# A change to a kernel

A Trainium2 kernel in Tile. Each change is traced through the code before it is run; then its result is given, and at the end why.

## The inputs

From the reference program:

~~~python
D_MODEL = 1024
BATCH = 1
SEQ = 256
DEPTH = 2
PLE_DIM = 256
HEAD_DIM = 64
DIFF_HEADS = 4
DSA_HEADS = 8
IDX_HEADS = 8
IDX_DIM = 64
TOPK_MAX = 256
N_GROUPS = 4
EXPERTS_PER_GROUP = 8
TOP_K_IN_GROUP = 2
D_EXPERT = 256
ROPE_THETA = 500000.0
ROT_DIM = HEAD_DIM // 4
Q_BLOCK = 128
LN_EPS = 1e-5
NEG_INF = -1e30
ALPHA = (2 * DEPTH) ** 0.25
BETA = (8 * DEPTH) ** -0.25
DIFF_WIDTH = DIFF_HEADS * 2 * HEAD_DIM
DSA_WIDTH = DSA_HEADS * HEAD_DIM
SPLIT_SIZES = (DIFF_WIDTH, DIFF_WIDTH, DIFF_WIDTH, DSA_WIDTH, DSA_WIDTH, DSA_WIDTH,
               IDX_HEADS * IDX_DIM, IDX_DIM, IDX_HEADS, D_MODEL, D_MODEL)
W_IN_COLS = sum(SPLIT_SIZES)
kernel_name = 'hybrid_diffattn_dsa_hiermoe_deepnorm'
_drawn_inputs = setup_inputs
def setup_inputs(seed: int = 0) -> dict:
    key = jax.random.key(seed)
    ks = jax.random.split(key, 24)
    L, D = DEPTH, D_MODEL
    G, E, F = N_GROUPS, EXPERTS_PER_GROUP, D_EXPERT
    nrm = lambda k, shape, scale: jax.random.normal(k, shape, jnp.float32) * scale
    return {
        'x': nrm(ks[0], (BATCH, SEQ, D), 1.0),
        'p': nrm(ks[1], (L, BATCH, SEQ, PLE_DIM), 1.0),
        'positions': jnp.broadcast_to(jnp.arange(SEQ, dtype=jnp.int32), (BATCH, SEQ)),
        'w_in': nrm(ks[2], (L, D, W_IN_COLS), D ** -0.5),
        'diff_lambda': nrm(ks[3], (L, 4, HEAD_DIM), 0.1),
        'diff_subln_g': 1.0 + nrm(ks[4], (L, 2 * HEAD_DIM), 0.01),
        'w_branch_diff': nrm(ks[5], (L, DIFF_WIDTH, D), DIFF_WIDTH ** -0.5),
        'w_branch_dsa': nrm(ks[6], (L, DSA_WIDTH, D), DSA_WIDTH ** -0.5),
        'w_out': nrm(ks[7], (L, D, D), BETA * D ** -0.5),
        'ln1_g': 1.0 + nrm(ks[8], (L, D), 0.01),
        'ln1_b': nrm(ks[9], (L, D), 0.01),
        'w_route_group': nrm(ks[10], (L, D, G), D ** -0.5),
        'b_route_group': nrm(ks[11], (L, G), 0.01),
        'w_route_expert': nrm(ks[12], (L, D, G * E), D ** -0.5),
        'b_route_expert': nrm(ks[13], (L, G * E), 0.01),
        'w_exp_gate': nrm(ks[14], (L, G, E, D, F), D ** -0.5),
        'w_exp_up': nrm(ks[15], (L, G, E, D, F), D ** -0.5),
        'w_exp_down': nrm(ks[16], (L, G, E, F, D), BETA * F ** -0.5),
        'w_ple': nrm(ks[17], (L, PLE_DIM, D), BETA * PLE_DIM ** -0.5),
        'w_ple_gate': nrm(ks[18], (L, D, D), D ** -0.5),
        'ln2_g': 1.0 + nrm(ks[19], (L, D), 0.01),
        'ln2_b': nrm(ks[20], (L, D), 0.01),
    }
def setup_inputs(seed=0):
    import zlib
    import numpy as np
    out = dict(_drawn_inputs(seed))
    spreads = {}
    factors = {'diff_lambda': 3.643,
     'diff_subln_g': 8.0,
     'ln1_g': 3.157,
     'ln1_b': 2.774,
     'b_route_group': 5.384,
     'b_route_expert': 6.103,
     'ln2_g': 3.479,
     'ln2_b': 3.238}
    for name, (base, spread) in spreads.items():
        noise = np.random.default_rng([zlib.crc32(name.encode()), seed]).standard_normal(out[name].shape)
        drawn = base * np.exp(spread * noise) if base else spread * noise
        out[name] = __import__('jax').numpy.asarray(drawn.astype(out[name].dtype))
    for name, factor in factors.items():
        out[name] = (out[name] * factor).astype(out[name].dtype)
    return out
~~~

## The kernel

This version passes the check below. Parts that the changes do not touch are left out, as marked.

~~~python
import math
from contextlib import ExitStack
import numpy as np
import concourse.bass as bass
import concourse.tile as tile
from concourse import mybir
from concourse.bass import ds
from concourse._compat import with_exitstack
F32 = mybir.dt.float32
F32R = mybir.dt.float32r
BF16 = mybir.dt.bfloat16
F16 = mybir.dt.float16
I32 = mybir.dt.int32
AF = mybir.ActivationFunctionType
OP = mybir.AluOpType
AX = mybir.AxisListType
PSUM = bass.MemoryType.PSUM
D = 1024
S = 256
DEPTH = 2
P = 128
KT = D // P
TT = S // P
HD = 64
ROT = 16
HALF = 8
THETA = 500000.0
TOPK = 64
NG, EPG = 4, 8
NE = NG * EPG
FE = 256
PLE = 256
EPS = 1e-5
NEG = -1e30
GONE = -3e38
TAKEN = -3.2e38
ALPHA = (2 * DEPTH) ** 0.25
FAR = 1000.0
NFIX = 6
NBIG = 12
SEC = ["iq", "sq", "sk", "sv", "dq", "dk", "dv", "ga0", "ga1", "gb0", "gb1"]
N_IN = 4 * len(SEC)
O_BR = N_IN
O_OUT = O_BR + 8
O_PLE = O_OUT + 8
O_PLG = O_PLE + 2
O_EXP = O_PLG + 8
N_SLOT = O_EXP + 6 * NE
class Arena:
    def __init__(self, n):
        self.n, self.clock, self.low = n, 0, n
        self.free_at = {b: b - n for b in range(n)}
    def take(self, load, young):
        assert self.free_at, "the arena is full"
        order = sorted(self.free_at, key=self.free_at.get)
        b = order[0] if load else order[max(0, len(order) - 1 - young)]
        del self.free_at[b]
        self.low = min(self.low, len(self.free_at))
        return b
    def give(self, b):
        self.clock += 1
        assert b not in self.free_at
        self.free_at[b] = self.clock
@with_exitstack
def tile_hybrid_trunk(ctx: ExitStack, tc: tile.TileContext, x_in, xT_in, pT_in, pos_in, ws, wik, wrt, lnv,
                      brt, lamv, sublnv, out, places=47, t2b=4, young=4, gsb=1, hTb=1, silb=2, nring=5, early=(4, 5, 6), nahead=4, apart=8, npre=36, wA=1, wB=1, wC=1, wD=1, wE=3, inorder=2, e0=3, e1=3,  nearly_=0, peng_=1, ifat=10, im=0, df=0, dh=15, nol=0, diag=1, rpool='0000', lastemb=1, lastat=6, pre_if=(4,5), npair=6, fh=False, fg=0, order=(0,1,2,6,3,7,4,8,5,9,10), engs=None, nemb=1, nwarm=9, nfine=2, nah=4, o1=False, o2=False, o3=True, o4=True, order2=True, pa=2, pb=7, f1=True):
    nc = tc.nc
    V, A, G = nc.vector, nc.scalar, nc.gpsimd
    class Tensor:
        last = None
        def matmul(self, *a, **k):
            self.last = nc.tensor.matmul(*a, **k)
        def transpose(self, *a, **k):
            self.last = nc.tensor.transpose(*a, **k)
    PE = Tensor()
    def behind(*instructions):
        c = ExitStack()
        for i in instructions:
            if i is not None:
                c.enter_context(tc.issue_after(i.ins))
        return c
    def in_turn():
        return tc.issue_after(PE.last.ins)
    cp = ctx.enter_context(tc.tile_pool(name="cp", bufs=1))
    wk = ctx.enter_context(tc.tile_pool(name="wk", bufs=2))
    ps = ctx.enter_context(tc.tile_pool(name="ps", bufs=4, space=PSUM))
    cnt = [0]
    def nm(s):
        cnt[0] += 1
        return f"{s}_{cnt[0]}"
    def acc():
        return ps.tile([P, 512], F32, tag="acc", bufs=4, name=nm("acc"))
    def bank():
        return ps.tile([P, 512], F32, tag="mm", bufs=4, name=nm("mm"))
    def wt(shape, dt, tag, bufs):
        return wk.tile(shape, dt, tag=tag, bufs=bufs, name=nm(tag))
    arena = Arena(places)
    class Held:
        def __init__(self, shape, dt=F32, load=False, place=None):
            self.b = arena.take(load, young) if place is None else place
            self.t = wk.tile([P, 1024], dt, tag=f"a{self.b}", bufs=1, name=nm("a"))
            if len(shape) == 2:
                names = "a b"
                self.v = self.t[:, :shape[0] * shape[1]].rearrange("p (a b) -> p a b", a=shape[0])
            else:
                self.v = self.t[:, :shape[0]]
        def free(self):
            arena.give(self.b)
    class Gathered:
        def __init__(self, held=True):
            self.h = Held([KT, P]) if held else None
            self.half = [self.h.v[:, 4 * i:4 * i + 4, :] if held else t2([P, 4, P]) for i in range(2)]
        def free(self):
            if self.h:
                self.h.free()
    def free(*hs):
        for h in hs:
            h.free()
    def load(l, i, shape):
        r = Held(shape, load=True)
        nc.sync.dma_start(r.t, ws[l, i])
        return r
    class Split:
        def __init__(self, nb):
            self.hi = [Held([4, S], F32R) for _ in range(nb // 4)]
            self.lo = [Held([4, S], F32R) for _ in range(nb // 4)]
        def get(self, k, t):
            ts = slice(t * P, (t + 1) * P)
            return self.hi[k // 4].v[:, k % 4, ts], self.lo[k // 4].v[:, k % 4, ts]
        def put(self, q, t, src):
            ts = slice(t * P, (t + 1) * P)
            split(self.hi[q].v[:, :, ts], self.lo[q].v[:, :, ts], src)
        def free(self):
            free(*self.hi, *self.lo)
    def t2(shape, dt=F32):
        return wt(shape, dt, "t2", t2b)
    def cuts(shape):
        t, at = t2(shape), [0]
        def cut(*shape, rows=P):
            n = math.prod(shape)
            c = t[:rows, at[0]:at[0] + n]
            at[0] += n
            assert at[0] <= 512
            names = "abc"[:len(shape)]
            return c.rearrange(f"p ({' '.join(names)}) -> p {' '.join(names)}", **dict(zip(names, shape)))
        return cut
    def bcast_load(src, offset, n, t):
        nc.sync.dma_start(t, bass.AP(tensor=src.tensor, offset=src.offset + offset, ap=[[0, P], [1, n]]))
    copied = [None, None]
    def split(hi, lo, src, eng=V):
        copied[0] = A.activation(hi, src, AF.Copy)
        copied[1] = eng.tensor_tensor(lo, src, hi, op=OP.subtract)
    if nwarm:
        z = t2([P, 512], BF16)
        V.memset(z, 0.0)
        b = bank()
        for _ in range(nwarm):
            PE.matmul(b, z[:, :P], z, start=True, stop=True)
        A.activation(wt([P, TT, 1], F32, "rs", 1)[:, 0], z[:, :1], AF.Sin)
    xT = Split(KT)
    ahead, ready = [], []
    nearly, peng = nearly_, peng_
    x0 = [Held([4, S]) for _ in range(2)]
    for k in range(0, KT, 2):
        w = Held([2, 512], load=True)
        ahead.append(w)
        step = 1 if k < nfine else 2
        for i in range(0, 2, step):
            c = slice(k % 4 + i, k % 4 + i + step)
            xv = x0[k // 4].v[:, c, :]
            nc.sync.dma_start(xv, xT_in[:, k + i:k + i + step, :])
            nc.sync.dma_start(w.t[:, i * 512:(i + step) * 512], ws[0, k // 2, :, i * 512:(i + step) * 512])
            split(xT.hi[k // 4].v[:, c, :], xT.lo[k // 4].v[:, c, :], xv)
    free(*x0)
    x = None
    identr = cp.tile([P, P], F32R, name="identr")
    ident = identr.bitcast(F32)
    identb = cp.tile([P, P], BF16, name="identb")
    trib = cp.tile([P, P], BF16, name="trib")
    onesb = cp.tile([P, P], BF16, name="onesb")
    cmb = cp.tile([P, S], BF16, name="cmb")
    iom = cp.tile([P, P], F16, name="iom")
    kbon = cp.tile([P, NE], F32, name="kbon")
    few = cp.tile([P, 8], F32, name="few")
    kid, mhalf, nlams = few[:, 0:2], few[:, 2:6], few[:, 6:6 + DEPTH]
    cs = cp.tile([P, TT, HALF], F32, name="cs")
    sn = cp.tile([P, TT, HALF], F32, name="sn")
    def causal(t):
        return cmb[:, P * (TT - 1 - t):]
    def constants():
        cut = cuts([P, 512])
# ... lines 192 to 201 left out
        V.tensor_scalar(cmb, jpf, float(P), NEG, op0=OP.is_gt, op1=OP.mult)
        G.iota(iom, pattern=[[1, P]], base=-int(FAR), channel_multiplier=0, allow_small_or_imprecise_dtypes=True)
        G.iota(kbon, pattern=[[-1, NE]], base=NE - 1, channel_multiplier=0, allow_small_or_imprecise_dtypes=True)
        V.tensor_scalar(kbon[:, :NFIX], kbon[:, :NFIX], 1.0e6, None, op0=OP.add)
        G.iota(kid[:, 0:1], pattern=[[0, 1]], base=0, channel_multiplier=1, allow_small_or_imprecise_dtypes=True)
        V.tensor_scalar(kid[:, 1:2], kid[:, 0:1], float(NFIX), 1.0e6, op0=OP.is_lt, op1=OP.mult)
        V.tensor_tensor(kid[:, 1:2], kid[:, 1:2], kid[:, 0:1], op=OP.subtract)
# ... lines 209 to 229 left out
        PIF = 3.14159250259
# ... lines 231 to 238 left out
    def factors(lv):
        cut = cuts([P, 512])
        lp, le = cut(DEPTH, 2, HD), cut(DEPTH, 2)
        lvv = lv.v.rearrange("p (l a b d) -> p l a b d", l=DEPTH, a=2, b=2)
        for l in range(DEPTH):
            V.tensor_tensor(lp[:, l], lvv[:, l, :, 0, :], lvv[:, l, :, 1, :], op=OP.mult)
        lv.free()
        V.tensor_reduce(le, lp, axis=AX.X, op=OP.add)
        A.activation(le, le, AF.Exp)
        V.tensor_tensor(nlams, le[:, :, 1], le[:, :, 0], op=OP.subtract)
        for l in range(DEPTH):
            V.tensor_scalar(nlams[:, l:l + 1], nlams[:, l:l + 1], -(0.8 - 0.6 * math.exp(-0.3 * l)), None, op0=OP.add)
    def mm3(o, xs, wh, wl, start, stop):
        PE.matmul(o, xs[0], wh, start=start, stop=False)
        PE.matmul(o, xs[0], wl, start=False, stop=False)
        PE.matmul(o, xs[1], wh, start=False, stop=stop)
    def parts(w, ring=None, eng=V, old=False):
        if ring:
            ring.append(ring.pop(0))
        r = Held([2, 512], F32R, load=old, place=ring[-1] if ring else None)
        split(r.v[:, 0, :], r.v[:, 1, :], w, eng)
        return r
    def proj(l, first, nk, xs, apart=0, ahead=(), ready=()):
        o = [acc() for _ in range(TT)]
        late = []
        def mm(t, kt, w):
            mm3(o[t], xs.get(kt, t), w.v[:, 0, :], w.v[:, 1, :], kt == 0, kt == nk - 1)
        for s in range(nk // 2):
            if not ready:
                r = ahead[s] if s < len(ahead) else load(l, first + s, [2, 512])
            for kt in (2 * s, 2 * s + 1):
                if ready:
                    w = ready[kt]
                elif kt < nk - apart or not ring:
                    w = parts(r.v[:, kt % 2, :], ring if kt < nk - apart else None)
                else:
                    w = parts(r.v[:, kt % 2, :], [ring.pop(0)])
                mm(0, kt, w)
                if kt < nk - apart:
                    mm(1, kt, w)
                else:
                    late.append((kt, w))
            if not ready:
# ... lines 282 to 286 left out
    def small_T(o, xs, kt, wh, wl):
        hi, lo = xs.hi[kt // 4].v[:, kt % 4, :], xs.lo[kt // 4].v[:, kt % 4, :]
        PE.matmul(o, wh, hi, start=kt == 0, stop=False)
        PE.matmul(o, wl, hi, start=False, stop=False)
        PE.matmul(o, wh, lo, start=False, stop=kt == KT - 1)
    def transpose4(src, xs, q, t):
        b = bank()
        for j in range(4):
            PE.transpose(b[:, j * P:(j + 1) * P], src[:, j * P:(j + 1) * P], ident)
        xs.put(q, t, b.rearrange("p (j q) -> p j q", j=4))
    def wide(i, l):
        r = Held([D])
        nc.sync.dma_start(r.v[0:1], lnv[l, i:i + 1])
        G.partition_broadcast(r.v, r.v[0:1])
        return r
    def halves(x):
        return [[x[t].v[:, h * 512:(h + 1) * 512] for h in range(2)] for t in range(TT)]
    class Norm:
        def __init__(self, z, y, g, b, done, resid=None):
            self.z, self.y, self.g, self.b, self.done, self.resid = z, y, g, b, done, resid
            self.st = wt([P, TT, 2, 6], F32, "st", 1)
            self.mv = wt([P, TT, 2], F32, "mv", 1)
            self.rs = wt([P, TT, 1], F32, "rs", 1)
        def stats(self, t):
            for h in range(2):
                if self.resid:
                    self.resid(t, h)
                V.bn_stats(self.st[:, t, h, :], self.z[t][h])
            V.bn_aggr(self.mv[:, t, :], self.st[:, t])
            V.tensor_scalar(self.rs[:, t], self.mv[:, t, 1:2], EPS, None, op0=OP.add)
            return G.tensor_tensor(self.rs[:, t], self.rs[:, t], mhalf[:, :1], op=OP.pow)
        def apply(self, t, ordered=False):
            i = None
            for h in range(2):
                c = slice(h * 512, (h + 1) * 512)
                y = self.y[t].v[:, c]
                with behind(i if ordered else None):
                    V.scalar_tensor_tensor(y, self.z[t][h], self.mv[:, t, 0:1], self.g[:, c], op0=OP.subtract, op1=OP.mult)
                i = V.scalar_tensor_tensor(y, y, self.rs[:, t], self.b[:, c], op0=OP.mult, op1=OP.add)
                self.done(t, h)
            return i
    def rope(q, nh, E):
        cb = cs[:, :, None, :].to_broadcast([P, TT, nh, HALF])
        sb = sn[:, :, None, :].to_broadcast([P, TT, nh, HALF])
        qa, qb = q[:, :, :, 0:HALF], q[:, :, :, HALF:ROT]
        r = t2([P, 4, TT, 8, HALF])
        E.tensor_tensor(r[:, 0, :, :nh], qa, cb, op=OP.mult)
        E.tensor_tensor(r[:, 1, :, :nh], qb, sb, op=OP.mult)
        E.tensor_tensor(r[:, 2, :, :nh], qb, cb, op=OP.mult)
        E.tensor_tensor(r[:, 3, :, :nh], qa, sb, op=OP.mult)
        E.tensor_tensor(qa, r[:, 0, :, :nh], r[:, 1, :, :nh], op=OP.subtract)
        E.tensor_tensor(qb, r[:, 2, :, :nh], r[:, 3, :, :nh], op=OP.add)
    def heads_T(o, scale, late=False):
        q, qT = Held([TT, 512]), Held([4, S])
        for t in range(TT):
            A.activation(q.v[:, t, :], o[t], AF.Copy)
        rope(q.v.rearrange("p t (h d) -> p t h d", d=HD), 8, V)
        def turned_():
            for t in range(TT):
                b = bank()
                for j in range(4):
                    PE.transpose(b[:, j * P:(j + 1) * P], q.v[:, t, j * P:(j + 1) * P], ident)
                A.activation(qT.v[:, :, t * P:(t + 1) * P], b.rearrange("p (j q) -> p j q", j=4), AF.Copy, scale=scale)
            q.free()
        if late:
            qT.later = turned_
        else:
            turned_()
        return qT
    ctx2 = ExitStack()
    for l in range(DEPTH):
        nlam = nlams[:, l:l + 1]
        ring = [arena.take(True, young) for _ in range(nring)]
        o = proj(l, 0, KT, xT, KT if l else 0, ahead, ready)
        ahead, ready = [], []
        if l == 0:
            constants()
        iq = heads_T(o, 1.0)
        def index_key():
            ikw = Held([KT, 72], load=True)
            nc.sync.dma_start(ikw.v, wik[l])
            ikh, ikl = Held([KT, 72], F32R), Held([KT, 72], F32R)
# ... lines 369 to 388 left out
            A.activation(ikT, b[:, :S], AF.Copy)
        smask = wt([P, TT, S], BF16, "sil", silb)
        iw = wt([P, TT, 8], F32, "iw", 1)
        ikT = wt([P, S], F32, "hT", hTb)
        def index_mask(iq, t):
            nk = P * (t + 1)
            sc = t2([P, S])
            per = 512 // nk
            ts = slice(t * P, (t + 1) * P)
            first = True
            for h0 in range(0, 8, 2 * per):
                bb = [bank(), bank()]
                for i in range(per):
                    for s in range(2):
                        PE.matmul(bb[s][:, i * nk:(i + 1) * nk], iq.v[s * 64:(s + 1) * 64, h0 // 2 + i, ts],
                                  ikT[s * 64:(s + 1) * 64, :nk], start=True, stop=True)
                for s in range(2):
                    r = t2([P, 512])
                    A.activation(r, bb[s], AF.Relu, scale=float(HD ** -0.5))
                    for i in range(per):
                        h = h0 + 2 * i + s
                        V.scalar_tensor_tensor(sc[:, :nk], r[:, i * nk:(i + 1) * nk], iw[:, t, h:h + 1],
                                               causal(t) if first else sc[:, :nk], op0=OP.mult, op1=OP.add)
                        first = False
            m8 = wt([P, 8], F32, "m8", 2)
            for r in range(TOPK // 8):
# ... lines 415 to 418 left out
        def scores(qT, kT, t, j0, per, mask):
# ... lines 420 to 423 left out
            if n == nk:
                mk = mask[:, None, :].to_broadcast([P, per, nk])
                for s in range(2):
                    PE.matmul(bb[s].rearrange("p (a k) -> p a k", k=nk), identb, mk, start=True, stop=False)
            for i in range(per):
                for s in range(2):
                    PE.matmul(bb[s][:, i * nk:(i + 1) * nk], qT.v[s * 64:(s + 1) * 64, j0 + i, ts],
                              kT.v[s * 64:(s + 1) * 64, j0 + i, :nk], start=n < nk, stop=n == nk and i == per - 1)
                if n < nk:
                    for s in range(2):
                        PE.matmul(bb[s][:, (i + 1) * nk - n:(i + 1) * nk], identb, mask, start=False, stop=True)
            return bb
        def softmax_rows(b, per, nk, sums):
            mx = wt([P, 4], F32, "mx", 4)
            V.tensor_reduce(mx[:, :per], b.rearrange("p (a k) -> p a k", k=nk), axis=AX.X, op=OP.max, negate=True)
            e = t2([P, 512])
            for i in range(per):
                A.activation(e[:, i * nk:(i + 1) * nk], b[:, i * nk:(i + 1) * nk], AF.Exp, bias=mx[:, i:i + 1],
                             accum_out=sums[i])
            return e
        def keys_first(e, n):
            b = bank()
            for j in range(n):
                PE.transpose(b[:, j * P:(j + 1) * P], e[:, j * P:(j + 1) * P], ident)
            eT = t2([P, 512])
            A.activation(eT[:, :n * P], b[:, :n * P], AF.Copy)
            return eT
        def projected_values(o):
            r = Held([TT, 512])
            for t in range(TT):
                A.activation(r.v[:, t, :], o[t], AF.Copy)
            return r
# ... lines 456 to 478 left out
        def diff(dq, dk, dv, yaT, t):
# ... lines 480 to 485 left out
            for j0 in range(0, 4, per):
                bb = scores(dq, dk, t, j0, per, causal(t)[:, t * P:] if diag else causal(t))
                e0 = softmax_rows(bb[0], per, nk, [s0[:, j0 + i:j0 + i + 1] for i in range(per)])
                e1 = softmax_rows(bb[1], per, nk, [s1[:, j0 + i:j0 + i + 1] for i in range(per)])
                js = slice(j0, j0 + per)
                V.reciprocal(cf[:, js], s1[:, js])
                V.scalar_tensor_tensor(cf[:, js], cf[:, js], nlam, s0[:, js], op0=OP.mult, op1=OP.mult)
                for i in range(per):
                    c = slice(i * nk, (i + 1) * nk)
                    V.scalar_tensor_tensor(e0[:, c], e1[:, c], cf[:, j0 + i:j0 + i + 1], e0[:, c], op0=OP.mult,
                                           op1=OP.add)
                eT = keys_first(e0, 4)
                for i in range(per):
                    h = j0 + i
# ... lines 500 to 520 left out
        def gate(h, i):
            g = Held([TT, 512])
            o = proj(l, 28 + 8 * i + 4 * h, KT, xT)
            for t in range(TT):
                A.activation(g.v[:, t, :], o[t], AF.Sigmoid)
            return g
        qs = float(HD ** -0.5)
        index_key()
        def then(o, *qs):
            for q in qs:
                if hasattr(q, "later"):
                    with in_turn():
                        q.later()
            return o
        with behind(*(lasts if l and o4 else ())):
            o = proj(l, 4, KT, xT)
        sq = heads_T(o, qs, dh & 1)
        if im == 0: index_mask(iq, 0)
        if l == 0:
            lv = Held([DEPTH * 4 * HD])
            nc.sync.dma_start(lv.v, bass.AP(tensor=lamv.tensor, offset=lamv.offset, ap=[[0, P], [1, DEPTH * 4 * HD]]))
        sk = heads_T(then(proj(l, 8, KT, xT), sq), 1.0, dh & 2)
        if im >= 1: index_mask(iq, 0)
        if im <= 1: index_mask(iq, 1)
        sv = projected_values(then(proj(l, 12, KT, xT), sk))
        if im >= 2: index_mask(iq, 1)
        iq.free()
        dq = heads_T(proj(l, 16, KT, xT), qs, dh & 4)
        ybT = Split(4)
        if l == 0:
            with tc.issue_after(copied[0].ins):
                factors(lv)
        sparse(sq, sk, sv, ybT, 0)
        dk = heads_T(then(proj(l, 20, KT, xT), dq), 1.0, dh & 8)
        sparse(sq, sk, sv, ybT, 1)
        free(sq, sk, sv)
        dv = projected_values(then(proj(l, 24, KT, xT), dk))
        yaT = Split(4)
        gs = wt([P, TT, P], F32, "gs", gsb)
        sg, br = gs[:, 0, :], gs[:, 1, :36]
        bcast_load(brt, l * 36, 36, br)
        bcast_load(sublnv, l * P, P, sg)
        gates = [gate(0, 0)]
        later = [diff(dq, dk, dv, yaT, 0)]
# ... lines 565 to 567 left out
        pT = wt([P, 2, S], F32, "pT", 1)
        nc.sync.dma_start(pT, pT_in[l])
        if l == 0:
            x = [Held([D], load=True) for _ in range(TT)]
            for t in range(TT):
                nc.sync.dma_start(x[t].v, x_in[:, t, :])
# ... lines 574 to 597 left out
        for h in range(2):
            o[h] = proj(l, O_OUT + 4 * h, KT, mT, apart * h)
        mT.free()
        for b in ring:
# ... lines 602 to 605 left out
        def add_mix(t, h):
            xv = x[t].v[:, h * 512:(h + 1) * 512]
            V.scalar_tensor_tensor(xv, xv, ALPHA, o[h][t], op0=OP.mult, op1=OP.add)
        wple = {}
        class Embed:
            def __init__(self, q):
                self.q = q
                self.w = [load(l, O_PLG + 2 * q + k4, [4, 256]) for k4 in range(2)]
                if q % 2 == 0:
                    wple[q // 2] = load(l, O_PLE + q // 2, [4, 256])
            def run(self, t):
                self.products(t)
                self.gate()
                self.add(t)
            def products(self, t, some=range(KT + 2)):
                q, ts = self.q, slice(t * P, (t + 1) * P)
                if 0 in some:
                    self.b = bank()
                b = self.b
                for k in some:
                    if k < KT:
                        PE.matmul(b[:, :256], xtT[k // 4].v[:, k % 4, ts], self.w[k // 4].v[:, k % 4, :], start=k == 0,
                                  stop=False)
                    else:
                        PE.matmul(b[:, 256:], pT[:, k - KT, ts], wple[q // 2].v[:, 2 * (q % 2) + k - KT, :], start=False,
                                  stop=k == KT + 1)
            def gate(self):
                b = self.b
                g = wt([P, 256], F32, "sil", silb)
                A.activation(g, b[:, :256], AF.Sigmoid)
                V.tensor_tensor(g, g, b[:, 256:], op=OP.mult)
                e = t2([P, 2, 256], F32R)
                split(e[:, 0, :], e[:, 1, :], g)
                self.e = e
            def add(self, t):
                q, e = self.q, self.e
                yq = ya[t][q // 2][:, (q % 2) * 256:(q % 2 + 1) * 256]
                for i in range(2):
                    PE.matmul(yq, identr, e[:, i, :], start=False, stop=False)
                if t == TT - 1:
                    free(*self.w)
                    if q % 2:
                        wple[q // 2].free()
        xtT = [Held([4, S]) for _ in range(2)]
        logits = bank()
        ya = [[acc() for _ in range(2)] for _ in range(TT)]
        alphai = wt([P, 2 * P], F32, "hT", hTb)[:, :P]
        V.tensor_scalar(alphai, ident, ALPHA, None, op0=OP.mult)
        emb = {0: Embed(0)}
        def turn(t, h):
            b = bank()
            for j in range(4):
                PE.transpose(b[:, j * P:(j + 1) * P], x[t].v[:, h * 512 + j * P:h * 512 + (j + 1) * P], ident)
            A.activation(xtT[h].v[:, :, t * P:(t + 1) * P], b.rearrange("p (j q) -> p j q", j=4), AF.Copy)
        def route(t, some=range(KT)):
            for k in some:
                PE.matmul(logits[:, t * 36:(t + 1) * 36], xtT[k // 4].v[:, k % 4, t * P:(t + 1) * P], wr36.v[:, k, :],
                          start=k == 0, stop=k == KT - 1)
        def residual(t, h):
            PE.matmul(ya[t][h], alphai, x[t].v[:, h * 512:(h + 1) * 512], start=True, stop=False)
        def normed(t, h):
            if t == 0:
                turn(t, h)
            elif h == 0:
                for f in (lambda: residual(0, 0), lambda: route(0), lambda: emb[0].products(0, range(0, wA)),
                          lambda: turn(1, 0)):
                    with in_turn():
                        f()
            else:
                for f in (lambda: emb[0].products(0, range(wA, wB)), lambda: turn(1, 1), lambda: route(1, range(4)),
                          lambda: emb[0].products(0, range(wB, wC)), lambda: route(1, range(4, KT)),
                          lambda: residual(0, 1), lambda: residual(1, 0), lambda: residual(1, 1)):
                    with in_turn():
                        f()
                if wD > wC:
                    with in_turn():
                        emb[0].products(0, range(wC, wD))
        norm = Norm(halves(x), x, lng.v, lnb.v, normed, add_mix)
        for t in range(TT):
            norm.stats(t)
            norm.apply(t, o1 and t == 1)
        free(lng, lnb, wr36)
        lv = logits[:, :TT * 36].rearrange("p (t n) -> p t n", t=TT)
# ... lines 689 to 727 left out
        def places_of(b, mask, cols):
            n = cols.stop - cols.start
            PE.matmul(b[:, 0:n], trib, mask[:, 0, :], start=True, stop=True)
            PE.matmul(b[:, n:2 * n], onesb, mask[:, 0, :], start=True, stop=False)
            PE.matmul(b[:, n:2 * n], trib, mask[:, 1, :], start=False, stop=True)
            V.scalar_tensor_tensor(posm[:, :, cols], mask, -FAR, b[:, :2 * n].rearrange("p (t e) -> p t e", t=TT),
                                   op0=OP.mult, op1=OP.add)
        groups = [[(r, 2, 64)] for r in range(0, 2 * npair, 2)]
        small = NBIG
        for r in range(2 * npair, NBIG):
            n = min(2, NE - small)
            groups.append([(r, 1, 64)] + ([(small, n, 32)] if n else []))
            small += n
        while small < NE:
            n = min(4, NE - small)
            groups.append([(small, n, 32)])
            small += n
        if order:
            groups = [groups[i] for i in order]
        def experts(gi):
            c = 0
            for r, n, w in groups[gi]:
                for i in range(n):
                    yield r + i, slice(c, c + w)
                    c += w
        def gather(gs, xg, halves=(0, 1)):
            for k4 in halves:
                b = bank()
                for k in range(4):
                    ks = slice((4 * k4 + k) * P, (4 * k4 + k + 1) * P)
                    for t in range(TT):
                        PE.matmul(b[:, k * P:(k + 1) * P], x[t].v[:, ks], gs[:, t, :], start=t == 0, stop=t == TT - 1)
                A.activation(xg.half[k4], b.rearrange("p (k s) -> p k s", k=4), AF.Copy)
        def ways(gs, weights, sT):
            b = bank()
            for t in range(TT):
                PE.transpose(b[:, t * P:(t + 1) * P], gs[:, t, :], ident)
            c = 2 * P
            for w in weights:
                n = w.shape[-1]
                for t in range(TT):
                    PE.matmul(b[:, c:c + n], gs[:, t, :], w[:, t, :], start=t == 0, stop=t == TT - 1)
                c += n
            V.tensor_copy(sT, b[:, :2 * P].rearrange("p (t q) -> p t q", t=TT))
            return b[:, 2 * P:c]
        marked = [None]
        def marks_of(gi):
            gs = wt([P, TT, P], F32, "gs", gsb)
            c = 0
            for r, n, w in groups[gi]:
                marked[0] = V.tensor_tensor(gs[:, :, c:c + n * w].rearrange("p t (e s) -> p t e s", e=n),
                                            iom[:, None, None, :w].to_broadcast([P, TT, n, w]),
                                            posm[:, :, r:r + n, None].to_broadcast([P, TT, n, w]), op=OP.is_equal)
                c += n * w
            return gs
        def ways_of(gi, gs):
            sT = wt([P, TT, P], F32R, "sT", 2)
            bw = ways(gs, [cw[:, :, r:r + n] for r, n, w in groups[gi]], sT)
            wsl = wt([P, 1], F32, "wsl", 3)
            for i, (r, sl) in enumerate(experts(gi)):
                V.tensor_copy(wsl[sl], bw[sl, i:i + 1])
            return sT, wsl
        def slots_of(gi):
            gs, xg = marks_of(gi), Gathered(gi >= fg)
            gather(gs, xg)
            return xg, *ways_of(gi, gs)
        b = bank()
        places = bank()
        with in_turn():
            for t in range(TT):
# ... lines 798 to 800 left out
        with in_turn():
            places_of(places, mkf[:, :, :NFIX], slice(0, NFIX))
        gs = marks_of(0)
        with tc.issue_after(marked[0].ins):
# ... lines 805 to 817 left out
            cbf = comb.rearrange("p t g e -> p t (g e)")
            first = Gathered(fh)
            key = cut(NE, rows=NE)
            V.scalar_tensor_tensor(key, b[:NE, 0:NE], float(NE), kbon[:NE], op0=OP.mult, op1=OP.add)
# ... lines 822 to 829 left out
        with in_turn():
            emb[0].products(0, range(wD, wE))
        with in_turn():
            gather(gs, first, (0,))
        b = bank()
        with in_turn():
            PE.matmul(b[0:1, 2 * NE:3 * NE], kid[:NE, 0:1], perm, start=True, stop=True)
            PE.matmul(b[0:1, 3 * NE:4 * NE], kcol[:, 0:1], perm, start=True, stop=True)
        ids = wt([1, NE + 1], I32, "ids", 1)
        cmi = ids[:, NE:]
# ... lines 840 to 843 left out
        with in_turn():
            b2 = bank()
            for t in range(TT):
                PE.transpose(b2[:NE, t * P:(t + 1) * P], cbf[:, t, :], ident)
            combT = wt([P, S], F32, "hT", hTb)[:NE]
            A.activation(combT, b2[:NE, :S], AF.Copy)
        cmx = cut(1, rows=1)
# ... lines 851 to 854 left out
        def between():
            with in_turn():
                gather(gs, first, (1,))
            with in_turn():
                for t in range(TT):
                    PE.matmul(b[:, t * NE:(t + 1) * NE], combT[:, t * P:(t + 1) * P], perm, start=True, stop=True)
            with in_turn():
                r = ways_of(0, gs)
# ... lines 863 to 867 left out
        ranks, fetched = {}, {}
        def fetch(r, j):
            if r >= NFIX and r not in ranks:
                ranks[r] = nc.sync.value_load(ids[0:1, r:r + 1], min_val=0, max_val=NE - 1)
            fetched[r, j] = Held([2, 512], load=True)
            if r < NFIX:
                src = ws[l, O_EXP + 6 * r + j]
            else:
                src = ws[l, ds(O_EXP + 6 * ranks[r] + j, 1)].rearrange("o p n -> (o p) n")
            nc.sync.dma_start(fetched[r, j].t, src)
        def weights_of(gi, js):
            for j in js:
                for r, _ in experts(gi):
                    if (r, j) not in fetched:
                        fetch(r, j)
            return [[fetched.pop((r, j)) for r, _ in experts(gi)] for j in js]
        def hidden_act(gu, wsl, sil):
            A.activation(sil, gu[:, :FE], AF.Sigmoid)
            V.scalar_tensor_tensor(sil, sil, wsl, gu[:, :FE], op0=OP.mult, op1=OP.mult)
            V.tensor_tensor(sil, sil, gu[:, FE:], op=OP.mult)
            return sil
        def turned(sil):
            b = bank()
            for f in range(2):
                PE.transpose(b[:, f * P:(f + 1) * P], sil[:, f * P:(f + 1) * P], ident)
            hT = wt([P, 2 * P], F32, "hT", hTb).rearrange("p (f s) -> p f s", f=2)
            A.activation(hT, b[:, :2 * P].rearrange("p (f s) -> p f s", f=2), AF.Copy)
            return hT
        def halves_of(yp):
            y = t2([P, 512], F32R), t2([P, 512], F32R)
            split(*y, yp)
            return y
        def combine(y, sT, h, t, stop=False):
            PE.matmul(ya[t][h], sT[:, t, :], y[0], start=False, stop=False)
            PE.matmul(ya[t][h], sT[:, t, :], y[1], start=False, stop=stop)
        def rest(r, start, chunks):
            er = nc.sync.value_load(ids[0:1, ds(r, 1)], min_val=0, max_val=NE - 1)
            def weights(j):
                w = Held([2, 512])
                nc.sync.dma_start(w.t, ws[l, ds(O_EXP + 6 * er + j, 1)].rearrange("o p n -> (o p) n"))
                return w
            pe_ = wt([P, 2, TT, 1], F32, "ce", 1)
            pe_, ce = pe_[:, 0], pe_[:, 1]
            V.tensor_copy(pe_, posm[:, :, ds(r, 1)])
            V.tensor_copy(ce, cw[:, :, ds(r, 1)])
            for c in range(chunks):
                g1 = wt([P, TT, P], F32, "gs", gsb)
                for t in range(TT):
                    V.tensor_scalar(g1[:, t, :], iom, float(start + P * c), pe_[:, t, :], op0=OP.add, op1=OP.is_equal)
                xg = Gathered()
                gather(g1, xg)
                sT = t2([P, TT, P], F32R)
                bw = ways(g1, [ce], sT)
                wsl = wt([P, 1], F32, "wsl", 3)
                V.tensor_copy(wsl, bw)
                gu = bank()
                for j in range(4):
                    w = weights(j)
                    for k in range(2):
                        kt = 2 * j + k
                        PE.matmul(gu, xg.half[kt // 4][:, kt % 4, :], w.v[:, k, :], start=kt == 0, stop=kt == KT - 1)
                    w.free()
                xg.free()
                hT = turned(hidden_act(gu, wsl, t2([P, FE])))
                yp = [bank() for _ in range(2)]
                for f in range(2):
                    w = weights(4 + f)
                    for h in range(2):
                        PE.matmul(yp[h], hT[:, f, :], w.v[:, h, :], start=f == 0, stop=f == 1)
                    w.free()
                for h in range(2):
                    y = halves_of(yp[h])
                    for t in range(TT):
                        combine(y, sT, h, t)
        for gi in range(len(groups)):
            for j in range(6):
                for r, _ in experts(gi):
                    if r < NFIX:
                        fetch(r, j)
        for q in range(1, 1 + nemb):
            emb[q] = Embed(q)
        def front(gi, xg, sT, wsl, between=None):
            sl = [sl for _, sl in experts(gi)]
            n = len(sl)
            wr = weights_of(gi, range(4))
            gu = bank()
            for kt in range(KT):
                for i in range(n):
                    PE.matmul(gu[sl[i], :], xg.half[kt // 4][:, kt % 4, sl[i]],
                              wr[kt // 2][i].v[:, kt % 2, :], start=kt == 0, stop=kt == KT - 1)
                if kt % 2:
                    free(*wr[kt // 2])
                if kt == KT // 2 - 1 and between:
                    sT, wsl = between()
            xg.free()
            return hidden_act(gu, wsl, wt([P, FE], F32, "sil", silb)), sT
        def back(gi, sil, sT):
            ysplit.clear()
            ysplits.clear()
            sl = [sl for _, sl in experts(gi)]
            n = len(sl)
            wr = weights_of(gi, range(4, 6))
            if gi == last and l < DEPTH - 1:
                ahead.extend(load(l + 1, i, [2, 512]) for i in range(len(ahead), KT // 2))
                ready.extend(parts(r.v[:, k, :], eng=G) for r in ahead[:nearly] for k in range(2))
            hT = turned(sil)
            ys = []
            for h in range(2):
                yp = bank()
                for f in range(2):
                    for i in range(n):
                        PE.matmul(yp[sl[i], :], hT[:, f, sl[i]], wr[f][i].v[:, h, :], start=f == 0, stop=f == 1)
                y = halves_of(yp)
                ysplits.append(copied[0])
                ysplit.append(copied[1])
                ys.append(y)
                for t in range(TT):
                    if gi < last:
                        combine(y, sT, h, t)
            free(*wr[0], *wr[1])
            return ys
        last = len(groups) - 1
        ysplit, ysplits, powers = [], [], []
        with in_turn():
            held = front(0, first, None, None, between)
        others = bank()
        with in_turn():
            places_of(others, mks[:, :, NFIX:], slice(NFIX, NE))
        for gi in range(len(groups)):
            if gi == e1:
                emb[0].products(0, range(wE, KT + 2))
                emb[0].gate()
                emb[0].add(0)
            if gi == e0:
                emb[0].run(1)
            if gi in early:
                q = 1 + early.index(gi)
                if q not in emb:
                    emb[q] = Embed(q)
                emb[q].run(0)
                if q < 3:
                    emb[q].run(1)
            if gi == ifat:
                for j in pre_if:
                    for r, _ in experts(gi):
                        fetch(r, j)
                if l < DEPTH - 1:
                    ahead.extend(load(l + 1, i, [2, 512]) for i in range(nah))
                most = nc.values_load(cmi[0:1, 0:1], min_val=0, max_val=S)
                with tc.If(most > 0):
                    with tc.For_i(0, NBIG, 1) as r:
                        rest(r, 64, 2)
                    with tc.For_i(NBIG, NE, 1) as r:
                        rest(r, 32, 1)
            after = front(gi + 1, *slots_of(gi + 1)) if gi + 1 < len(groups) else None
            if gi == lastat and (l == DEPTH - 1 or lastemb == 2):
                emb[3].run(1)
            ys, sT = back(gi, *held), held[1]
            held = after
            if gi == last - 1:
                lng, lnb = wide(2, l), wide(3, l)
                xn = [Held([D]) for _ in range(TT)]
                if l < DEPTH - 1:
                    xT = Split(KT)
        free(*xtT)
        def finish(t, h):
            c = slice(h * 512, (h + 1) * 512)
            if l < DEPTH - 1:
                transpose4(xn[t].v[:, c], xT, h, t)
            else:
                nc.sync.dma_start(out[:, t, c], xn[t].v[:, c])
        norm = Norm(ya, xn, lng.v, lnb.v, finish)
        ends = []
        for t in range(TT):
            if t == 1 and l < DEPTH - 1 and lastemb < 2:
                with behind(ends[0] if f1 else None):
                    emb[3].gate()
                emb[3].add(1)
            for h in range(2):
                combine(ys[h], sT, h, t, True)
            if t == 0 and l < DEPTH - 1 and lastemb < 2:
                emb[3].products(1)
            with behind((ysplit[1] if o3 else None) if t == 0 else (copied[1] if order2 else None)):
                power = norm.stats(t)
            ends.append(power)
            ends[t:] = [norm.apply(t, o2)]
            powers.append(power)
        lasts = copied[:]
        if l < DEPTH - 1:
            for k in range(KT):
                with behind(ysplits[min(k, 1)], powers[0] if k >= pa else None, powers[1] if k >= pb else None):
                    ready.append(parts(ahead[k // 2].v[:, k % 2, :], eng=G, old=True))
            free(*ahead)
        free(lng, lnb, *x)
        x = xn
def lay_out(inputs):
    f = {k: np.asarray(v) for k, v in inputs.items()}
    x = f["x"].reshape(S, D)
    w_in = f["w_in"]
    cols = np.cumsum([0, 512, 512, 512, 512, 512, 512, 512, 64, 8, 1024, 1024])
    off = dict(zip(["dq", "dk", "dv", "sq", "sk", "sv", "iq", "ik", "iw", "ga", "gb"], cols))
    off["ga0"], off["ga1"], off["gb0"], off["gb1"] = off["ga"], off["ga"] + 512, off["gb"], off["gb"] + 512
    ws = np.empty((DEPTH, N_SLOT, P, 1024), np.float32)
    wik = np.empty((DEPTH, P, KT, 72), np.float32)
    wrt = np.empty((DEPTH, P, KT, 36), np.float32)
    def rows(w):
        return w.reshape(-1, 2, P, w.shape[-1]).transpose(0, 2, 1, 3).reshape(-1, P, 1024)
    for l in range(DEPTH):
        for i, s in enumerate(SEC):
            ws[l, 4 * i:4 * i + 4] = rows(w_in[l][:, off[s]:off[s] + 512])
        for h in range(2):
            c = slice(h * 512, (h + 1) * 512)
            ws[l, O_BR + 4 * h:O_BR + 4 * h + 2] = rows(f["w_branch_diff"][l][:, c])
            ws[l, O_BR + 4 * h + 2:O_BR + 4 * h + 4] = rows(f["w_branch_dsa"][l][:, c])
            ws[l, O_OUT + 4 * h:O_OUT + 4 * h + 4] = rows(f["w_out"][l][:, c])
        ws[l, O_PLE:O_PLE + 2] = f["w_ple"][l].reshape(2, P, 2, 2, 256).transpose(2, 1, 3, 0, 4).reshape(2, P, 1024)
        g = f["w_ple_gate"][l].reshape(2, 4, P, 4, 256)
        ws[l, O_PLG:O_PLG + 8] = g.transpose(3, 0, 2, 1, 4).reshape(8, P, 1024)
        e = ws[l, O_EXP:].reshape(NE, 6, P, 1024)
        gu = e[:, :4].reshape(NE, 4, P, 2, 2, FE)
        for j, n in enumerate(("w_exp_gate", "w_exp_up")):
            gu[:, :, :, :, j, :] = f[n][l].reshape(NE, 4, 2, P, FE).transpose(0, 1, 3, 2, 4)
        e[:, 4:] = f["w_exp_down"][l].reshape(NE, 2, P, D)
        wik[l] = w_in[l][:, off["ik"]:off["ik"] + 72].reshape(KT, P, 72).transpose(1, 0, 2)
        wrt[l] = np.concatenate([f["w_route_group"][l], f["w_route_expert"][l]], axis=1).reshape(KT, P, 36).transpose(1, 0, 2)
    return {
        "x_in": np.ascontiguousarray(x.reshape(TT, P, D).transpose(1, 0, 2)),
        "xT_in": np.ascontiguousarray(x.T.reshape(KT, P, S).transpose(1, 0, 2)),
        "pT_in": np.ascontiguousarray(f["p"].reshape(DEPTH, S, 2, P).transpose(0, 3, 2, 1)),
        "pos_in": np.ascontiguousarray(f["positions"].reshape(TT, P).T),
        "ws": ws,
        "wik": wik,
        "wrt": wrt,
        "lnv": np.ascontiguousarray(np.stack([f["ln1_g"], f["ln1_b"], f["ln2_g"], f["ln2_b"]], axis=1)),
        "brt": np.ascontiguousarray(np.concatenate([f["b_route_group"], f["b_route_expert"]], axis=1)),
        "lamv": np.ascontiguousarray(f["diff_lambda"].reshape(DEPTH, 4 * HD)),
        "sublnv": np.ascontiguousarray(f["diff_subln_g"]),
    }
def kernel(**inputs):
    import concourse.bacc as _bacc
    import concourse.tile as _tile
    from concourse import mybir as _mybir
    from concourse.bass_utils import run_bass_kernel_spmd as _run
    nc = _bacc.Bacc("TRN2", target_bir_lowering=False, num_devices=1)
    arrays = lay_out(inputs)
    args = [nc.dram_tensor(n, a.shape, _mybir.dt.from_np(a.dtype), kind="ExternalInput").ap() for n, a in arrays.items()]
    o = nc.dram_tensor("out", (P, TT, D), _mybir.dt.float32, kind="ExternalOutput").ap()
    with _tile.TileContext(nc) as tc:
        tile_hybrid_trunk(tc, *args, o)
    r = _run(nc, [arrays], core_ids=[0])
    got = r.results[0]["out"]
    return np.ascontiguousarray(got.transpose(1, 0, 2)).reshape(1, S, D)
~~~

## The check

Each version is built for the chip and then run in the instruction-level simulator with its race detector on. The run must end, and the outputs must be finite and agree with the reference within bounds. A version can fail by a data race, a semaphore race, a deadlock, NaN or inf, wrong values, a read of memory that it has not written, or a refusal by the build. The simulator fills memory that was never written with NaN and refuses most reads of bytes that still belong to an earlier tile. Tile gives a tile its slot at its first write; tiles of one tag take their slots in the order in which the code first writes them, while other ready work may be reordered; a deadlock over slots is found when the kernel is built.

## Change 1, to the kernel above

~~~diff
--- before.py
+++ after.py
@@ -63,7 +63,7 @@
         self.free_at[b] = self.clock
 @with_exitstack
 def tile_hybrid_trunk(ctx: ExitStack, tc: tile.TileContext, x_in, xT_in, pT_in, pos_in, ws, wik, wrt, lnv,
-                      brt, lamv, sublnv, out, places=47, t2b=4, young=4, gsb=1, hTb=1, silb=2, nring=5, early=(4, 5, 6), nahead=4, apart=8, npre=36, wA=1, wB=1, wC=1, wD=1, wE=3, inorder=2, e0=3, e1=3,  nearly_=0, peng_=1, ifat=10, im=0, df=0, dh=15, nol=0, diag=1, rpool='0000', lastemb=1, lastat=6, pre_if=(4,5), npair=6, fh=False, fg=0, order=(0,1,2,6,3,7,4,8,5,9,10), engs=None, nemb=1, nwarm=9, nfine=2, nah=4, o1=False, o2=False, o3=True, o4=True, order2=True, pa=2, pb=7, f1=True):
+                      brt, lamv, sublnv, out, places=47, t2b=4, young=4, gsb=1, hTb=1, silb=2, nring=5, early=(4, 5, 6), nahead=4, apart=8, npre=36, wA=1, wB=1, wC=1, wD=1, wE=3, inorder=2, e0=3, e1=3,  nearly_=0, peng_=1, ifat=1, im=0, df=0, dh=15, nol=0, diag=1, rpool='0000', lastemb=1, lastat=6, pre_if=(4,5), npair=6, fh=False, fg=0, order=(0,1,2,6,3,7,4,8,5,9,10), engs=None, nemb=1, nwarm=9, nfine=2, nah=4, o1=False, o2=False, o3=True, o4=True, order2=True, pa=2, pb=7, f1=True):
     nc = tc.nc
     V, A, G = nc.vector, nc.scalar, nc.gpsimd
     class Tensor:
@@ -1008,18 +1008,14 @@
                 if q < 3:
                     emb[q].run(1)
             if gi == ifat:
-                for j in pre_if:
-                    for r, _ in experts(gi):
-                        fetch(r, j)
-                if l < DEPTH - 1:
-                    ahead.extend(load(l + 1, i, [2, 512]) for i in range(nah))
                 most = nc.values_load(cmi[0:1, 0:1], min_val=0, max_val=S)
+            after = front(gi + 1, *slots_of(gi + 1)) if gi + 1 < len(groups) else None
+            if gi == ifat:
                 with tc.If(most > 0):
                     with tc.For_i(0, NBIG, 1) as r:
                         rest(r, 64, 2)
                     with tc.For_i(NBIG, NE, 1) as r:
                         rest(r, 32, 1)
-            after = front(gi + 1, *slots_of(gi + 1)) if gi + 1 < len(groups) else None
             if gi == lastat and (l == DEPTH - 1 or lastemb == 2):
                 emb[3].run(1)
             ys, sT = back(gi, *held), held[1]
~~~

### Trace

1. The diff, hunk by hunk.
- Hunk 1: `ifat` goes from 10 to 1, so the `tc.If` block is traced at gi = 1 instead of at the last group.
- Hunk 2a: the `pre_if` fetches and the `ahead.extend(...)` loads before the If are removed (arena tags `a{b}`).
- Hunk 2b: `front(gi + 1, *slots_of(gi + 1))` moves ahead of the If. Tags from which it and `rest` take tiles: "sT" (2), "wsl" (3), "sil" (2), "gs" (1), "hT" (1), "t2" (4), "mm" (4), "ce" (1), arena places.

2. Removed loads. `weights_of` has `if (r, j) not in fetched: fetch(r, j)`, so the down weights are fetched in `back`. At `gi == last`, `range(len(ahead), KT // 2)` now runs 0..3 and loads all four. Both are written before their first read.

3. Groups: 0..5 are pairs (0,2,64)..(10,2,64); 6..10 are (12,4,32)..(28,4,32). With `order`, gi 0, 1, 2 are experts 0-1, 2-3, 4-5, all below NFIX = 6, and gi 3 is experts 12-15. All six slots of experts 0..5 are fetched before the loop.

4. An If block is scheduled as a unit: nothing outside interleaves with it. A tile first written before it and read after it keeps its slot throughout, and every tile inside must find a slot among the rest. Trace order at gi = 1: `front(2)`, If, `back(1)`, then in gi = 2 `front(3)`, `back(2)`.

5. "sil" (2 slots): sil of group 1 (read by `turned` in `back(1)`) and sil of group 2 are both live. `rest` uses `hidden_act(gu, wsl, t2([P, FE]))`, so it asks for no "sil" slot. Is a third live, such as `smask`? Its readers are in attention, long finished. Closed.

6. "sT" (2 slots): sT of group 0 was last read in `back(0)` at gi = 0; groups 1 and 2 hold both slots. `rest` takes `sT = t2([P, TT, P], F32R)`. Closed. "wsl" (3): each is consumed in its `front`. "gs" (1): consumed in `slots_of(2)` before the If. "hT" (1): `alphai` was last read by `residual`, `combT` in `between`, hT of group 0 in `back(0)`; free for `turned` in `rest`.

7. "mm" (4 slots), live across the If. Before the change `e0 = e1 = 3` finished `emb[0]` long before gi = 10. Now `emb[0].b`, first written by `products(0, range(0, wA))` inside `normed`, is continued at `gi == e1` = 3 and read by `gate()` there. It holds one slot across the If, leaving three. `others` is read by the vector op in `places_of`, before the loop. `gu` of `front(2)` is consumed by `hidden_act`. The last uses of `logits`, `places` and `b` lie in left-out lines; they precede `front(1)`.

8. Does `rest` run in three banks? `gather`: two banks, each freed by its copy. `ways`: one, freed after `V.tensor_copy(wsl, bw)`. `gu`: one. `turned`: its bank is read by the hT copy, after `gu` is released. `yp`: two at once, since `f == 0` writes both before `f == 1`. `yp[0]` needs hT, so both earlier banks are done. The peak need is 2, under 3. No cycle.

9. "t2" (4): `first = Gathered(fh)` with `fh=False` used two, released in `front(0)`; `fg=0` makes later ones Held. In `rest`: sT, sil, then y0, y1 for h = 0 make four; h = 1 needs two more, with sil free after `turned` and the h = 0 pair free after `combine`. That needs three slots at least. Whether the tile behind `cut` holds `posm` and `cw`, and so one slot, is left out; three remain even then, and sil is free before `halves_of`.

10. Arena: is a free place there? Live at the If: `x` 2, `xtT` 2, `emb[0]` 3, `emb[1]` 2, down weights of experts 2..5 8; 17 of 47. Group 2's gate weights were freed in `front(2)`. `rest` holds at most `xg` and one `w`, and frees both. A free place has all its readers traced earlier. Closed.

11. Inputs of `rest`. `posm[:, :, NFIX:]` is written by `places_of(others, ...)` before the loop; `ids`, `cmi` and `cw` are written in left-out lines ahead of the loop. `combine` adds into `ya` with `start=False`, after the four `residual` calls with `start=True`; `stop` comes at the end. Adding earlier alters only the summation order. `values_load` now sits before `front(2)` and reads `cmi`, already written.

12. Registers. The `ranks` loads for r ≥ 6 now follow the If.

13. Weighing. The riskiest new condition is `emb[0].b` occupying an "mm" slot through the If; `yp = [bank() for _ in range(2)]` bounds the need at two of the three left. Full "sil" and "sT" tags are avoided by the `t2` calls in `rest`. The remaining risk is a lifetime in left-out lines causing a slot deadlock. The forecast is a pass.

Verdict before the run: it passes the check (chance of passing: 66 in 100).

### Result

The version deadlocked.

~~~text
DeadlockException: Deadlock detected!
Tile a_1114_5484 (needed by I-5485, InstDMACopy from kernel.py::121) is waiting for a slot of tag 'a3' of pool 'wk' (bufs=1); all of that tag's slots are held by a_277_1487.
Tile a_1117_5504 (needed by I-5505, InstDMACopy from kernel.py::121) is waiting for a slot of tag 'a37' of pool 'wk' (bufs=1); all of that tag's slots are held by a_278_1488.
Tile pT_1176_5779 (needed by I-5780, InstDMACopy from kernel.py::569) is waiting for a slot of tag 'pT' of pool 'wk' (bufs=1); all of that tag's slots are held by pT_276_1485.
Tile a_688_3418 (needed by I-3419, InstDMACopy from kernel.py::121) is waiting for a slot of tag 'a45' of pool 'wk' (bufs=1); all of that tag's slots are held by a_399_2078.
Tile a_689_3420 (needed by I-3421, InstDMACopy from kernel.py::121) is waiting for a slot of tag 'a2' of pool 'wk' (bufs=1); all of that tag's slots are held by a_400_2080.
Tile a_687_3416 (needed by I-3417, InstDMACopy from kernel.py::121) is waiting for a slot of tag 'a1' of pool 'wk' (bufs=1); all of that tag's slots are held by a_458_2306.
Tile a_729_3603 (needed by I-3604, InstDMACopy from kernel.py::121) is waiting for a slot of tag 'a30' of pool 'wk' (bufs=1); all of that tag's slots are held by a_459_2308.
Tile a_730_3605 (needed by I-3606, InstDMACopy from kernel.py::121) is waiting for a slot of tag 'a38' of pool 'wk' (bufs=1); all of that tag's slots are held by a_460_2310.
Tile a_1024_5043 (needed by I-5044, InstDMACopy from kernel.py::121) is waiting for a slot of tag 'a46' of pool 'wk' (bufs=1); all of that tag's slots are held by a_391_2069.
Tile mm_497_2545 (needed by I-2516, BassTileConditionalBlock from kernel.py::1014) is waiting for a slot of tag 'mm' of pool 'ps' (bufs=4); only 1 of that tag's slots is held (by mm_407_2128), but this control-flow block can't start until as many are free as its body uses.
If the tiles on a line above must be live at the same time, raise bufs= for their tag or give some of them another tag.
[cut]
~~~

## Why change 1 failed

Another version passed the same check. Against the failing version:

~~~diff
--- before.py
+++ after.py
@@ -63,7 +63,7 @@
         self.free_at[b] = self.clock
 @with_exitstack
 def tile_hybrid_trunk(ctx: ExitStack, tc: tile.TileContext, x_in, xT_in, pT_in, pos_in, ws, wik, wrt, lnv,
-                      brt, lamv, sublnv, out, places=47, t2b=4, young=4, gsb=1, hTb=1, silb=2, nring=5, early=(4, 5, 6), nahead=4, apart=8, npre=36, wA=1, wB=1, wC=1, wD=1, wE=3, inorder=2, e0=3, e1=3,  nearly_=0, peng_=1, ifat=1, im=0, df=0, dh=15, nol=0, diag=1, rpool='0000', lastemb=1, lastat=6, pre_if=(4,5), npair=6, fh=False, fg=0, order=(0,1,2,6,3,7,4,8,5,9,10), engs=None, nemb=1, nwarm=9, nfine=2, nah=4, o1=False, o2=False, o3=True, o4=True, order2=True, pa=2, pb=7, f1=True):
+                      brt, lamv, sublnv, out, places=47, t2b=4, young=4, gsb=1, hTb=1, silb=2, nring=5, early=(4, 5, 6), nahead=4, apart=8, npre=36, wA=1, wB=1, wC=1, wD=1, wE=3, inorder=2, e0=3, e1=3,  nearly_=0, peng_=1, ifat=3, im=0, df=0, dh=15, nol=0, diag=1, rpool='0000', lastemb=1, lastat=6, pre_if=(4,5), npair=6, fh=False, fg=0, order=(0,1,2,6,3,7,4,8,5,9,10), engs=None, nemb=1, nwarm=9, nfine=2, nah=4, o1=False, o2=False, o3=True, o4=True, order2=True, pa=2, pb=7, f1=True):
     nc = tc.nc
     V, A, G = nc.vector, nc.scalar, nc.gpsimd
     class Tensor:
~~~

The deciding line is the one for `mm_497_2545`, needed by the `BassTileConditionalBlock`. One of the four "mm" slots is held by `mm_407_2128`, and the block "can't start until as many are free as its body uses". That rule comes from the message.

One chunk of `rest` calls `bank()` seven times: `gather` 2, `ways` 1, `gu` 1, `turned` 1, `yp` 2. Three slots were free and the block did not start, so it wants all four.

The holder is `emb[0].b`, by the numbering that `nm` gives. If `a_391` is the first place of `xtT`, then `a_399` and `a_400` are the two weight loads of `emb[0]`: the other `xtT` place, `logits`, four "acc" banks and `alphai` lie between. Its `wple` load, the three tiles of `Norm` and the two banks of `turn` at t = 0 follow, and the next name is `mm_407`. It is first written by `emb[0].products(0, range(0, wA))` in `normed`, and it is finished and read only under `if gi == e1:`, with `e1=3`. With `ifat=1` the If is traced before that. The block waits for the slot, and the slot's release waits for work behind the block. The lines on `a3`, `pT` and the other places are likely later loads stalled behind this cycle.

The repair sets `ifat=3`. At gi = 3, `emb[0].gate()` and `emb[0].run(1)` come before the If, so no such bank lives across it. The original `ifat=10` was protected the same way. This cures the cycle.

On a chip. The build stops while the instructions are being ordered, so no program exists and nothing reaches a chip.

The trace in hindsight. Step 7 found the holder: "It holds one slot across the If, leaving three." Step 8 then closed it wrongly: "The peak need is 2, under 3. No cycle." It assumed, following step 4's "every tile inside must find a slot among the rest", that tiles in the body take slots one at a time, as they do outside control flow. The block in fact starts here only when the "mm" slots that its body uses, all four, are free. Counting the seven `bank()` calls per chunk of `rest` against `bufs=4` would have shown a demand for the whole tag, with one slot held until `gi == e1`.

Step 9 uses the same peak argument. A chunk makes six `t2` tiles against `t2b=4`, so "three remain even then" is no proof; the printed part of the message names no "t2" wait. Step 7's remark that the last use of `places` is left out is not supported: the last use that is printed is the read in `places_of`. Step 13 repeats step 8's error when it says that `yp` bounds the need at two of the three left, and the forecast of a pass rests on it.

To carry over. When a `tc.If` block is moved, count per tag the tiles that its body allocates, not their peak overlap. If they reach `bufs`, check that no other tile of that tag is written before the block and read after it; if they are fewer, check that such tiles leave as many slots free as the body uses.
